# A change to a kernel

A Trainium2 kernel in Tile. Each change is traced through the code before it is run; then its result is given, and at the end why.

## The inputs

From the reference program:

~~~python
D_MODEL = 1024
BATCH = 1
SEQ = 256
DEPTH = 2
D_FF = 2816
DEEPNORM_ALPHA = (2.0 * DEPTH) ** 0.25
DEEPNORM_BETA = (8.0 * DEPTH) ** -0.25
LN_EPS = 1e-5
RMS_EPS = 1e-6
CONV_K = 4
GDN_QK_HEADS = 4
GDN_V_HEADS = 8
GDN_DK = 128
GDN_DV = 128
GDN_CHUNK = 64
GDN_QK_W = GDN_QK_HEADS * GDN_DK
GDN_V_W = GDN_V_HEADS * GDN_DV
GDN_CONV_DIM = 2 * GDN_QK_W + GDN_V_W
SSD_D_INNER = D_MODEL
SSD_HEADDIM = 64
SSD_HEADS = SSD_D_INNER // SSD_HEADDIM
SSD_GROUPS = 2
SSD_STATE = 128
SSD_CHUNK = 128
SSD_CONV_DIM = SSD_D_INNER + 2 * SSD_GROUPS * SSD_STATE
HYB_IN = GDN_CONV_DIM + GDN_V_W + 2 * GDN_V_HEADS + SSD_D_INNER + SSD_CONV_DIM + SSD_HEADS
HYB_OUT = GDN_V_W + SSD_D_INNER
NSA_HEADS = 16
NSA_GROUPS = 2
NSA_DK = 64
NSA_DV = 64
ROPE_DIM = NSA_DK // 4
ROPE_THETA = 500000.0
CMP_LEN = 32
CMP_STRIDE = 16
CMP_HIDDEN = 256
SEL_LEN = 64
SEL_TOPK = 8
SEL_LOCAL = 2
FORCE_SCORE = 1e4
WINDOW = 512
Q_BLOCK = 128
kernel_name = 'hybrid_gdn_ssd_nsa_macaron_deepnorm'
~~~

The reference program's inputs, by name, type and shape:

~~~text
x: float32 [1, 256, 1024]
positions: int32 [1, 256]
ln_g: float32 [2, 3, 1024]
ln_b: float32 [2, 3, 1024]
ffn_w_in: float32 [2, 2, 1024, 5632]
ffn_w_out: float32 [2, 2, 2816, 1024]
hyb_w_in: float32 [1, 1024, 5664]
gdn_conv_w: float32 [1, 4, 2048]
gdn_a_log: float32 [1, 8]
gdn_dt_bias: float32 [1, 8]
gdn_norm_w: float32 [1, 128]
ssd_conv_w: float32 [1, 4, 1536]
ssd_conv_b: float32 [1, 1536]
ssd_a_log: float32 [1, 16]
ssd_dt_bias: float32 [1, 16]
ssd_d: float32 [1, 16]
ssd_norm_w: float32 [1, 1024]
hyb_w_out: float32 [1, 2048, 1024]
nsa_w_in: float32 [1, 1024, 1840]
nsa_cmp_pos: float32 [1, 2, 32, 64]
nsa_cmp_w1: float32 [1, 2, 2048, 256]
nsa_cmp_w2: float32 [1, 2, 256, 64]
nsa_w_out: float32 [1, 1024, 1024]
~~~

## The kernel

This version passes the check below. Parts that the changes do not touch are left out, as marked.

~~~python
import math
from contextlib import ExitStack
import numpy as np
import concourse.bass as bass
import concourse.tile as tile
from concourse import mybir
F32 = mybir.dt.float32
F32R = mybir.dt.float32r
I32 = mybir.dt.int32
AF = mybir.ActivationFunctionType
OP = mybir.AluOpType
AX = mybir.AxisListType.X
AX2 = mybir.AxisListType.XY
PSUM = bass.MemoryType.PSUM
P = 128
# ... lines 16 to 35 left out
def H3(t, h):
    return t.rearrange("p (h t) -> p h t", h=h)
# ... lines 38 to 53 left out
        return V(self, (), 0, self.shape[0], np.arange(n, dtype=np.int32).reshape(self.shape[1:]), self.dtype)
class V:
# ... lines 56 to 68 left out
    def rearrange(self, pat, **sizes):
        def toks(s):
            out, cur = [], None
            for w in s.replace("(", " ( ").replace(")", " ) ").split():
                if w == "(":
                    cur = []
                elif w == ")":
                    out.append(cur)
                    cur = None
                elif cur is None:
                    out.append([w])
                else:
                    cur.append(w)
            return out
        left, right = (toks(s) for s in pat.split("->"))
        assert left[0] == right[0] and len(left[0]) == 1
        dims = {}
        for grp, n in zip(left[1:], self.ids.shape, strict=True):
            known = 1
            free = None
            for w in grp:
                if w in sizes:
                    dims[w] = sizes[w]
                    known *= sizes[w]
                else:
                    assert free is None
                    free = w
            if free is not None:
                dims[free] = n // known
        names = [w for g in left[1:] for w in g]
        x = self.ids.reshape([dims[w] for w in names])
        x = x.transpose([names.index(w) for g in right[1:] for w in g])
        shape = []
        for g in right[1:]:
            n = 1
            for w in g:
                n *= dims[w]
            shape.append(n)
        return self._new(("re", pat, sizes), x.reshape(shape))
    def to_broadcast(self, shape):
        return self._new(("bc", list(shape)), np.broadcast_to(self.ids, shape[1:]))
    def bitcast(self, dt):
        return self._new(("bit", dt), self.ids, dtype=dt)
    def real(self):
        x = self.t.real
        for s in self.chain:
# ... lines 115 to 118 left out
            elif s[0] == "bc":
                x = x.to_broadcast(s[1])
# ... lines 121 to 126 left out
class Plan:
# ... lines 128 to 136 left out
        self.tiles = []
# ... lines 138 to 145 left out
    def add(self, eng, fn, args, kw, alts=None):
# ... lines 147 to 153 left out
        op.tiles = []
# ... lines 155 to 194 left out
    def price(self, op, eng, fn, args, kw):
# ... lines 196 to 216 left out
        if eng == "scalar":
            rows = args[0].p1 - args[0].p0
            more = (340 if rows <= 32 else 125 if rows <= 64 else 0) if fn == "activation" and N > 128 else 0
# ... lines 220 to 259 left out
    TABLES = {"Exp": "exp", "Silu": "silu", "Sin": "silu"}
# ... lines 261 to 460 left out
class K:
# ... lines 462 to 468 left out
    def one(self, shape, name, dtype=F32, bufs=1):
# ... lines 470 to 472 left out
    def sm(self, shape, name, bufs=1, dtype=F32):
        n = 1
        for s in shape[1:]:
            n *= s
        if self.arena is None or self.arena[1] + n > 1024:
            self.arena = [self.m4(1024, "arena"), 0]
        t, o = self.arena
        self.arena[1] += n
        v = t[:shape[0], o:o + n]
        if dtype != F32:
            v = v.bitcast(dtype)
        if len(shape) > 2:
            names = "abcdef"[:len(shape) - 1]
            v = v.rearrange(f"p ({' '.join(names)}) -> p {' '.join(names)}", **dict(zip(names, shape[1:])))
        return v
    def m4(self, n, name, stream="M", dtype=F32):
        quota = QUOTAS[stream]
        return self.plan.tile("m4", [P, 1024], dtype, name, stream=stream, quota=quota)[:, :n]
# ... lines 491 to 495 left out
    def consts(self):
# ... lines 497 to 506 left out
        self.ident = sel("ident", OP.is_equal, 1, -1)
# ... lines 508 to 516 left out
    def zero(self, t):
# ... lines 518 to 520 left out
        self.nc.sync.dma_start(H3(t, n), self.zeros[:, None, :].to_broadcast([P, n, P]))
# ... lines 522 to 582 left out
    def transpose_half(self, x, b, h, q, scale=None, c0=None):
# ... lines 584 to 586 left out
        for j in range(4):
            nc.tensor.transpose(pt[:, j * P:(j + 1) * P], h[:, c0 + j * P:c0 + (j + 1) * P], self.ident)
# ... lines 589 to 658 left out
    def layer_norm(self, b, acc, s, gb, x, last):
        nc, V = self.nc, self.nc.vector
# ... lines 661 to 663 left out
        sl = [slice(0, 512), slice(512, 1024)]
# ... lines 665 to 680 left out
    def scale_h(self, b):
        for c in range(2):
            s = slice(c * 512, (c + 1) * 512)
            self.nc.scalar.activation(self.ah[b][:, s], self.ah[b][:, s], AF.Copy, scale=ALPHA)
    def out_terms(self, acc, terms, first, last, then):
        n = len(terms)
        def go(b, f, c):
            st, w = terms[f]
            cs = slice(c * 512, (c + 1) * 512)
# ... lines 690 to 703 left out
    def ffn(self, l, j, x, then):
# ... lines 705 to 716 left out
        def out_mm(b, f, g, wo, cols=range(2)):
            for c in cols:
                cs = slice(c * 512, (c + 1) * 512)
                bs = slice(b * P, (b + 1) * P)
# ... lines 721 to 725 left out
        both = None
# ... lines 727 to 738 left out
        for b in range(2):
            for s in range(NT):
# ... lines 741 to 746 left out
                nc.scalar.activation(sg, ps[:, :256], AF.Silu)
                nc.vector.tensor_tensor(sg, ps[:, 256:], sg, OP.mult)
                pt = self.bank("mp")
                for e in range(2):
                    nc.tensor.transpose(pt[:, e * P:(e + 1) * P], sg[:, e * P:(e + 1) * P], self.ident)
# ... lines 752 to 767 left out
        for s in range(NT, DFF // 256):
# ... lines 769 to 776 left out
            for e in range(2):
# ... lines 778 to 782 left out
                nc.scalar.activation(sg, sg, AF.Silu)
# ... lines 784 to 809 left out
    def level_masks(self):
# ... lines 811 to 823 left out
        nc.vector.tensor_reduce(hm, self.ident.rearrange("p (q a c) -> p a q c", a=2, c=16), AX2, OP.add)
        return lm, hm
    def conv_tile(self, ps, cw, off, n, c, bias, dst):
# ... lines 827 to 836 left out
        nc.scalar.activation(dst, cv, AF.Silu)
    def sigmoid(self, dst, src):
        V = self.nc.vector
        V.tensor_scalar(dst, src, -1.0, 87.0, OP.mult, OP.min)
        self.nc.scalar.activation(dst, dst, AF.Exp)
        V.tensor_scalar(dst, dst, 1.0, None, OP.add)
        V.reciprocal(dst, dst)
    def decays(self, g, dst, stream, bank):
        nc = self.nc
        for q in range(2):
            bm = self.m4(1024, "bm", stream, F32R).rearrange("p (e h t) -> p e h t", e=2, h=4)
            for e in range(2):
                nc.gpsimd.affine_select(bm[:, e], g[e][:, q * 4:q * 4 + 4, None].to_broadcast([P, 4, P]),
# ... lines 850 to 855 left out
    def z_gate(self, x, w_in, c0, zs):
        ws = [self.tok_weights(w_in, c0 + c * 512, 512) for c in range(2)]
        for b in range(2):
            for c in range(2):
                ps = self.bank("ps")
                self.proj_tok(x, b, ws[c], ps)
                self.nc.scalar.activation(zs[b][:, c * 512:(c + 1) * 512], ps, AF.Silu)
    def z_gate_steps(self, x, w_in, c0, zs, gated):
        for c in range(2):
            w = self.tok_weights(w_in, c0 + c * 512, 512)
            for b in range(2):
# ... lines 867 to 872 left out
                self.nc.scalar.activation(z, z, AF.Silu)
            gated.append(c)
    def hybrid(self, x, then):
        self.arena = None
        nc, i = self.nc, self.i
        V = nc.vector
# ... lines 879 to 881 left out
        two = lambda t: t.rearrange("p (h r) -> p h r", r=2)
# ... lines 883 to 889 left out
        nc.tensor.transpose(pt[:, :125], cwr[:125, :], self.ident[:125, :125])
# ... lines 891 to 912 left out
        for b in range(2):
            nc.tensor.transpose(pt[:, b * 32:(b + 1) * 32], smT[:, b * P:(b + 1) * P], self.ident[:32, :32])
        sm = self.sm([P, 2, 32], "smg")
# ... lines 916 to 918 left out
        self.sigmoid(beta, sm[:, :, 0:8])
        xs = self.sm([P, 2, 24], "xs")
        V.tensor_tensor(xs, sm[:, :, 8:32], dtb[:, None, :].to_broadcast([P, 2, 24]), OP.add)
# ... lines 922 to 937 left out
        V.scalar_tensor_tensor(g, sp, -1.0, rate[:, None, :].to_broadcast([P, 2, 24]), OP.mult, OP.mult)
# ... lines 939 to 962 left out
        for n, src in enumerate((kT, qT)):
            sq = H3(self.m4(1024, "sq"), 4)
            nc.scalar.activation(sq, src, AF.Square)
            for h in range(4):
                o, c = n * 4 + h, h % 2
                nc.tensor.matmul(pn[c * 32:(c + 1) * 32], one_of[:, 31 - o:63 - o], sq[:, h, :],
                                 start=n == 0 and h < 2, stop=n == 1 and h > 1, tile_position=(0, c * 32))
# ... lines 970 to 972 left out
        for b in range(2):
            nc.tensor.transpose(pn[:, b * 64:(b + 1) * 64], snT[:, b * P:(b + 1) * P], self.ident[:64, :64])
# ... lines 975 to 981 left out
        nc.gpsimd.tensor_tensor(fl(rn), fl(ss), self.mhalf.to_broadcast([P, 16]), OP.pow)
# ... lines 983 to 989 left out
        for b in range(2):
            V.tensor_tensor(two(bp[:, b, :]), two(beta[:, b, :]), rk2[:, b, :, None].to_broadcast([P, 4, 2]), OP.mult)
        bcT = xT = snw = None
        oT, blk, vts = [None, None], [], [None, None]
        over, turned, gated = [], [], []
        def delta():
            for b in range(2):
                tb = slice(b * P, (b + 1) * P)
# ... lines 998 to 1005 left out
                V.tensor_tensor(km, H3(pk, 4), self.m_lt[:, None, :].to_broadcast([P, 4, P]), OP.mult)
                V.tensor_tensor(qm, H3(pq, 4), self.m_le[:, None, :].to_broadcast([P, 4, P]), OP.mult)
# ... lines 1008 to 1012 left out
                V.tensor_tensor(d4, d4, qm[:, :, None, :].to_broadcast([P, 4, 2, P]), OP.mult)
                blk.append(dict(attnT=DT, AT=AT))
            QS = [slice(32 * Q, 32 * Q + 32) for Q in range(4)]
# ... lines 1016 to 1023 left out
            for b in range(2):
                yield
                for Q in range(4):
                    self.copy(z5(Z)[QS[Q], :, :, b, :].rearrange("p r a h -> p h a r"),
                              blk[b]['AT'][QS[Q], :, QS[Q]].rearrange("p h (a r) -> p h a r", a=2))
# ... lines 1029 to 1031 left out
            for j in range(15):
                u = tmp[:, j + 1:, :j + 1]
                V.tensor_tensor(u, Ab[:, j + 1:, j, None].to_broadcast([P, 15 - j, j + 1]),
                                W[:, j, None, :j + 1].to_broadcast([P, 15 - j, j + 1]), OP.mult)
# ... lines 1036 to 1040 left out
            for b, d in enumerate(blk):
# ... lines 1042 to 1049 left out
                for q in range(2):
                    yield
                    pt = self.bank("acc")
                    for h in range(4):
                        nc.tensor.transpose(pt[:, h * P:(h + 1) * P], Y[:, q * 4 + h, :], self.ident)
                    for c in range(2):
                        cp = slice(c * 64, c * 64 + 64)
                        self.copy(X[cp, q * 4:q * 4 + 4, :], H3(pt, 4)[cp, :, cp])
                d['Y'], d['X'], d['T'] = Y, X, Tt
            CP = [slice(0, 64), slice(64, 128)]
            for lev in (4, 5):
                n = 1 << lev
                nb = 32 // n
                half = lambda t, q: t.rearrange("p h (j two i) -> p h j two i", two=2, i=n)[:, :, :, q, :]
                m = lm[:, lev - 4, :].rearrange("p (j i) -> p j i", i=n)
                for b, d in enumerate(blk):
# ... lines 1066 to 1069 left out
                    for h in range(8):
                        for cp in CP:
                            nc.tensor.matmul(pT[cp, h * 32:(h + 1) * 32], AT[cp, h, cp], half(X, 0)[cp, h],
                                             start=True, stop=True)
                    V.tensor_tensor(half(Tt, 0), packed(pT), m[:, None].to_broadcast([P, 8, nb, n]), OP.mult)
# ... lines 1075 to 1077 left out
                    for h in range(8):
                        for cp in CP:
                            nc.tensor.matmul(pX[cp, h * 32:(h + 1) * 32], Y[cp, h, cp], half(Tt, 0)[cp, h],
                                             start=True, stop=True)
                    V.tensor_tensor(half(X, 0), half(X, 0), packed(pX), OP.subtract)
                    yield
                    for h in range(8):
                        for cp in CP:
                            nc.tensor.matmul(pY[cp, h * 32:(h + 1) * 32], Tt[cp, h, :], half(Y[cp, :, cp], 1)[:, h],
                                             start=True, stop=True)
                    for cp in CP:
                        y = half(Y[cp, :, cp], 1)
# ... lines 1090 to 1092 left out
            for b, d in enumerate(blk):
# ... lines 1094 to 1106 left out
            for h in range(4):
                nc.tensor.transpose(pt[:, h * P:(h + 1) * P], kT[:, h, 0:P], self.ident)
            V.tensor_tensor(kd.rearrange("p (h r) t -> p h r t", r=2),
                            H3(pt, 4)[:, :, None, :].to_broadcast([P, 4, 2, P]),
                            two(ek[:, 0, 0:8])[:, :, :, None].to_broadcast([P, 4, 2, P]), OP.mult)
# ... lines 1112 to 1114 left out
            for b, d in enumerate(blk):
                tb = slice(b * P, (b + 1) * P)
# ... lines 1117 to 1131 left out
                for q in range(2):
# ... lines 1133 to 1136 left out
                    V.tensor_tensor(vn[:, q * 4:q * 4 + 4, :], H3(ps, 4),
                                    bp[:, b, q * 4:q * 4 + 4, None].to_broadcast([P, 4, P]), OP.mult)
# ... lines 1139 to 1148 left out
            for b, d in enumerate(blk):
                tb = slice(b * P, (b + 1) * P)
                attnT, vn = d['attnT'], d['vn']
                o = H3(self.m4(1024, f"o{b}"), 8)
                for q in range(2):
                    qs = slice(q * 4, q * 4 + 4)
                    if b == 1:
# ... lines 1156 to 1160 left out
                        V.tensor_tensor(o[:, qs, :], H3(ps, 4), eg[:, 1, qs, None].to_broadcast([P, 4, P]), OP.mult)
# ... lines 1162 to 1175 left out
                V.tensor_copy(two(rqb), rq[:, b, :, None].to_broadcast([P, 4, 2]))
# ... lines 1177 to 1179 left out
                nc.gpsimd.tensor_tensor(so[:, 3, :], so[:, 2, :], self.mhalf.to_broadcast([P, 8]), OP.pow)
# ... lines 1181 to 1188 left out
        def space():
# ... lines 1190 to 1192 left out
            for b, d in enumerate(blk):
                tb = slice(b * P, (b + 1) * P)
                vt = H3(self.m4(1024, f"vt{b}"), 8)
                for q in range(2):
                    yield
                    pt = self.bank("mp")
                    for h in range(4):
                        nc.tensor.transpose(pt[:, h * P:(h + 1) * P], vT[q][:, h, tb], self.ident)
                    V.tensor_tensor(vt[:, q * 4:q * 4 + 4, :].rearrange("p (h r) t -> p h r t", r=2),
                                    pt.rearrange("p (h r t) -> p h r t", h=2, r=2),
                                    rkinv[:, b, q * 2:q * 2 + 2, None, None].to_broadcast([P, 2, 2, P]), OP.mult)
# ... lines 1204 to 1222 left out
        def space2():
# ... lines 1224 to 1226 left out
            for q in range(2):
                while len(over) <= q:
                    yield 'wait'
                cols = slice(q * 512, (q + 1) * 512)
                hs = slice(8 + q * 8, 16 + q * 8)
                xds, ys = (self.m4(1024, f"{n}{q}", "S").rearrange("p (b c) -> p b c", b=2) for n in ("xdt", "y"))
                S0 = None
                for b in range(2):
                    tb = slice(b * P, (b + 1) * P)
# ... lines 1236 to 1238 left out
                    for c in range(4):
                        nc.tensor.transpose(pt[:, c * P:(c + 1) * P], xT[q][:, c, tb], self.ident)
                    V.tensor_tensor(hv(xdt), hv(pt), sp[:, b, hs, None].to_broadcast([P, 8, 64]), OP.mult)
                    V.tensor_tensor(hv(y), hv(pt), dsk[:, q * 8:q * 8 + 8, None].to_broadcast([P, 8, 64]), OP.mult)
# ... lines 1243 to 1249 left out
                    V.tensor_tensor(G, G, cb[:, None, :].to_broadcast([P, 8, P]), OP.mult)
# ... lines 1251 to 1255 left out
                    if b == 1:
                        yield
                        po = self.bank("mp")
                        nc.tensor.matmul(po, bcT[:, 2 + q, tb], S0, start=True, stop=True)
                        t = self.m4(512, "yo", "S")
                        V.tensor_tensor(hv(t), hv(po), eg[:, 1, hs, None].to_broadcast([P, 8, 64]), OP.mult)
                        V.tensor_tensor(y, y, t, OP.add)
                    else:
                        V.tensor_tensor(hv(xdt), hv(xdt), ek[:, 0, hs, None].to_broadcast([P, 8, 64]), OP.mult)
# ... lines 1265 to 1267 left out
                        nc.tensor.transpose(pt[:, :P], bcT[:, q, tb], self.ident)
# ... lines 1269 to 1289 left out
        def out_a():
# ... lines 1291 to 1293 left out
            for s in range(4):
                wo = self.unit_rows(w_out, 2 * s, 2, 0, D)
                for e in range(2):
                    for b in range(2):
                        for c in range(2):
                            cs = slice(c * 512, (c + 1) * 512)
# ... lines 1300 to 1308 left out
    def rope_tables(self):
        nc, V = self.nc, self.nc.vector
# ... lines 1311 to 1320 left out
        V.tensor_tensor(ang, pf[:, :, None].to_broadcast([P, 2, 8]), frq[:, None, :].to_broadcast([P, 2, 8]), OP.mult)
# ... lines 1322 to 1336 left out
            src = ang
            for c in parts:
                V.scalar_tensor_tensor(r, k, -c, src, OP.mult, OP.add)
                src = r
            if off:
                V.tensor_scalar(r, r, off, None, OP.add)
            V.tensor_scalar(r, r, 3.1415925, -3.1415925, OP.min, OP.max)
            o = self.sm([P, 2, 8], f"cs{n}")
            nc.scalar.activation(o, r, AF.Sin)
            self.cs.append(o)
    def tt(self, out, a, b, op):
        self.plan.add("gpsimd", "tensor_tensor", (out, a, b, op), {}, alts=[("vector", "tensor_tensor", (out, a, b, op), {})])
    def rope(self, x, b, heads):
        c, s = (t[:, b, None, :].to_broadcast([P, heads, 8]) for t in self.cs)
        x1, x2 = x[:, :, 0:8], x[:, :, 8:16]
        tmp = self.sm([P, 4, 8, 8], "rtmp", bufs=2)
        a, d, e, f = (tmp[:, n, :heads, :] for n in range(4))
        self.tt(a, x1, c, OP.mult)
        self.tt(d, x2, s, OP.mult)
        self.tt(e, x2, c, OP.mult)
        self.tt(f, x1, s, OP.mult)
        self.tt(x1, a, d, OP.subtract)
        self.tt(x2, e, f, OP.add)
    def nsa(self, x, then):
        self.arena = None
        nc, i = self.nc, self.i
        V = nc.vector
        w_in = i['nsa_w_in'][0].rearrange("(k p) n -> p k n", p=P)
        BIG = 2.0 ** 100
        pr = self.sm([32, P], "pr")
        w2r = self.sm([P, 2, 2, 64], "w2r")
        with self.late():
            nc.sync.dma_start(pr, i['nsa_cmp_pos'][0].rearrange("v (i two) d -> (v i) (two d)", two=2))
            nc.sync.dma_start(w2r, i['nsa_cmp_w2'][0].rearrange("v (a p) d -> p v a d", p=P))
        pt = self.bank("mp")
        nc.tensor.transpose(pt[:, :32], pr, self.ident[:32, :32])
        pos = self.sm([P, 2, 16], "cpos")
        V.tensor_copy(pos, H3(pt[:, :32], 2))
        w2d = self.sm([P, 2, 2, 64], "w2d")
        for c in range(2):
            nc.gpsimd.tensor_copy(w2d[:, :, c, :], w2r[:, 0])
        self.rope_tables()
        def chunk(r):
            out = []
            for k0, nk in ((0, 6), (6, 2)):
                v3 = lambda t, nk=nk: t[:, :nk * 280].rearrange("p (k n) -> p k n", k=nk)
                ks = slice(k0, k0 + nk)
                parts = self.unit([(lambda t, v3=v3: v3(t)[:, :, 0:256], w_in[:, ks, 1280 + r * 256:1536 + r * 256]),
                                   (lambda t, v3=v3: v3(t)[:, :, 256:280], w_in[:, ks, 1792 + r * 24:1816 + r * 24])],
                                  [lambda t, v3=v3, e=e: v3(t)[:, e:min(e + 3, nk), :] for e in range(0, nk, 3)])
                out += [(hi[:, k, :], lo[:, k, :]) for hi, lo in parts for k in range(hi.shape[1])]
            return out
        ws = [chunk(r) for r in range(2)]
        ktok = self.m4(1024, "ktok").rearrange("p (b r g c d) -> p b r g c d", b=2, r=2, g=2, c=2)
        vtok = self.m4(512, "vtok").rearrange("p (b r d) -> p b r d", b=2, r=2)
        gat = self.sm([P, 2, 48], "gat")
        def kv(b):
            for r in range(2):
                ps = self.bank("ps")
                yield from self.proj_tok_steps(x, b, ws[r], ps[:, :280])
                nc.scalar.activation(ktok[:, b, r, :, 0, :], H3(ps[:, :128], 2), AF.Copy)
                self.copy(vtok[:, b, r, :], ps[:, 128:256])
                self.copy(gat[:, b, r * 24:(r + 1) * 24], ps[:, 256:280])
        mz = H3(self.m4(512, "mz"), 4)
        nc.gpsimd.memset(mz, 0.0)
        nc.gpsimd.affine_select(mz, mz, pattern=[[0, 4], [-1, P]], compare_op=OP.is_ge, fill=-BIG, base=0,
                                channel_multiplier=1)
        fixed = self.m4(1024, "fixed", dtype=F32R)
        mr, idr = H3(fixed[:, :512], 4), fixed[:, 512:640]
        self.copy(mr, mz)
        self.copy(idr, self.ident)
        cm = self.sm([P, 2, 2, 15], "cm")
        for b in range(2):
            nc.gpsimd.affine_select(cm[:, 0, b, :], self.ones[:, :15], pattern=[[-16, 15]], compare_op=OP.is_ge,
                                    fill=0.0, base=b * P - 31, channel_multiplier=1)
        V.tensor_scalar(cm[:, 1], cm[:, 0], BIG, -BIG, OP.mult, OP.add)
        def blk(name, w):
            m = self.sm([P, P // w], name)
            nc.gpsimd.affine_select(m, self.ones[:, :P // w], pattern=[[-w, P // w]], compare_op=OP.is_ge, fill=0.0,
                                    base=0, channel_multiplier=1)
# ... lines 1417 to 1423 stand in the diff
        qT = [H3(self.m4(1024, f"qT{b}"), 8) for b in range(2)]
        qs = [[H3(self.m4(1024, f"qs{b}{g}", dtype=F32R), 8) for g in range(2)] for b in range(2)]
        def queries(g, w, bs):
            gs = slice(g * 512, (g + 1) * 512)
            for b in bs:
                ps = self.bank("ps")
                for k in range(KD):
                    self.mm3(ps, self.xb(x, b, k), w[k], k == 0, k == KD - 1)
                    yield
                nc.scalar.activation(q[b][:, gs], ps, AF.Copy, scale=0.125)
                yield
                pt = self.bank("mp")
                for c in range(4):
                    nc.tensor.transpose(pt[:, c * P:(c + 1) * P], q[b][:, g * 512 + c * P:g * 512 + (c + 1) * P], self.ident)
                self.copy(qT[b][:, g * 4:g * 4 + 4, :], H3(pt, 4))
                self.rope(H3(q[b][:, gs], 8), b, 8)
                yield
                pt = self.bank("mp")
                for c in range(4):
                    nc.tensor.transpose(pt[:, c * P:(c + 1) * P], q[b][:, g * 512 + c * P:g * 512 + (c + 1) * P], self.ident)
                s = qs[b][g].rearrange("p (c two) t -> p c two t", two=2)
                up, dn = slice(0, 64), slice(64, 128)
                for e, (hi, lo) in enumerate(((up, dn), (dn, up))):
                    src = H3(pt, 4)[hi]
                    self.copy(s[hi, :, e, :], src)
                    V.tensor_tensor(s[lo, :, e, :], src, s[hi, :, e, :].bitcast(F32), OP.subtract)
                done.add(("q", g, b))
        kd = [self.m4(1024, f"kd{n}", dtype=F32R).rearrange("p (g r t) -> p g r t", g=2, r=2) for n in range(2)]
        def keys(b):
            self.rope(ktok[:, b, :, :, 0, :].rearrange("p r g d -> p (r g) d"), b, 4)
            nc.gpsimd.tensor_copy(ktok[:, b, :, :, 1, :], ktok[:, b, :, :, 0, :])
            pt = self.bank("mp")
            for r in range(2):
                for g in range(2):
                    o = (g * 2 + r) * P
                    nc.tensor.transpose(pt[:, o:o + P], ktok[:, b, r, g].rearrange("p c d -> p (c d)"), self.ident)
            tb = slice(b * P, (b + 1) * P)
            self.split(kd[0][:, :, :, tb], kd[1][:, :, :, tb], pt.rearrange("p (g r t) -> p g r t", g=2, r=2))
        wq = self.tok_weights(w_in, 0, 512)
        done = set()
        def wait(*what):
            while not done.issuperset(what):
                yield 'wait'
        def dense():
            for b in range(2):
                yield from kv(b)
                if b == 1:
                    yield from compress_in()
                yield from queries(0, wq, [b])
                keys(b)
                self.sigmoid(gat[:, b], gat[:, b])
                done.add(("k", b))
                self.scale_h(b)
# ... lines 1477 to 1483 stand in the diff
            wc = self.unit_cols(w_in, 1024, 256)
            nc.gpsimd.memset(X[:, :, :, :, 15:16], 0.0)
            for v in range(2):
                ps = self.bank("ps")[:, :T]
                yield from self.proj_steps(x, wc[v], ps)
                for g in range(2):
                    src = ps[g * 64:(g + 1) * 64]
                    self.copy(F[0:64, v, g, :], src)
                    self.copy(F[64:128, v, g, 0:255], src[:, 1:256])
                for a in range(2):
                    f = F[:, v, :, 16 * a:16 * a + 240].rearrange("p g (c k two) -> p k g c two", k=8, two=2)[:, :, :, :, 0]
                    V.tensor_tensor(X[:, v, a * 8:(a + 1) * 8, :, :15], f,
                                    pos[:, v, a * 8:(a + 1) * 8, None, None].to_broadcast([P, 8, 2, 15]), OP.add)
            done.add("X")
        def compress():
            yield from wait("X")
            for v in range(2):
                ph = self.bank("mp")[:, :256]
                w1 = i['nsa_cmp_w1'][0, v].rearrange("(k p) n -> p k n", p=P)
                for h in range(4):
                    r3 = H3(self.m4(1024, "w1"), 4)
                    nc.sync.dma_start(r3, w1[:, h * 4:h * 4 + 4, :])
                    for c in range(4):
                        nc.tensor.matmul(ph[c * 32:(c + 1) * 32], X[:, v, h * 4 + c].rearrange("p g c -> p (g c)"),
                                         r3[:, c, :], start=h == 0, stop=h == 3, tile_position=(0, c * 32))
                    yield
                part = self.sm([P, 256], "part", bufs=2)
                self.copy(part, ph)
                yield
                pm = self.bank("mp")
# ... lines 1514 to 1520 stand in the diff
                    for a in range(2):
                        nc.tensor.matmul(pk[:, :32], w2d[:, a].rearrange("p c d -> p (c d)"),
                                         hid[:, a].rearrange("p g c -> p (g c)"), start=a == 0, stop=a == 1)
                    V.tensor_tensor(kcb, H3(pk[:, :32], 2)[:, :, None, :].to_broadcast([P, 2, 2, 16]),
                                    b64[:, None, :, None].to_broadcast([P, 2, 2, 16]), OP.mult)
                else:
                    hr = self.m4(512, "hr").rearrange("p (a g n c) -> p a g n c", a=2, g=2, n=8)
                    V.tensor_copy(hr.rearrange("p a g n c -> p (a g) n c"),
                                  hid.rearrange("p a g c -> p (a g) c")[:, :, None, :].to_broadcast([P, 4, 8, 16]))
                    yield
                    pv = self.bank("mp")
                    for g in range(2):
# ... lines 1533 to 1540 stand in the diff
            for c in range(8):
                nc.tensor.matmul(pc[:, c * 32:(c + 1) * 32], qT[b][:, c, :], kcb[:, c // 4].rearrange("p h c -> p (h c)"),
                                 start=True, stop=True)
            e = self.sm([P, 16, 16], "ecmp", bufs=2)
            nc.gpsimd.memset(e[:, :, 15:16], 0.0)
            ev = e[:, :, :15]
            V.tensor_tensor(ev, H3(pc[:, :256], 16)[:, :, :15], cm[:, 1, b, None, :].to_broadcast([P, 16, 15]), OP.add)
            mx = self.sm([P, 3, 16], "mxc", bufs=2)
            V.tensor_reduce(mx[:, 0], ev, AX, OP.max)
            V.tensor_tensor(ev, ev, mx[:, 0, :, None].to_broadcast([P, 16, 15]), OP.subtract)
            nc.scalar.activation(ev, ev, AF.Exp)
            V.tensor_tensor(ev, ev, cm[:, 0, b, None, :].to_broadcast([P, 16, 15]), OP.mult)
            V.tensor_reduce(mx[:, 1], ev, AX, OP.add)
            V.tensor_scalar(mx[:, 1], mx[:, 1], 1e-30, None, OP.max)
            V.reciprocal(mx[:, 2], mx[:, 1])
            V.tensor_tensor(mx[:, 2], mx[:, 2], gv[:, :, 0], OP.mult)
            V.tensor_tensor(ev, ev, mx[:, 2, :, None].to_broadcast([P, 16, 15]), OP.mult)
            done.add(("e", b))
            yield
            pt = self.bank("mp")
            for g in range(2):
                nc.tensor.transpose(pt[:, g * P:(g + 1) * P], e[:, g * 8:g * 8 + 8, :].rearrange("p h c -> p (h c)"), self.ident)
            self.copy(eT[b], H3(pt[:, :256], 2))
            done.add(("c", b))
        eT = [self.sm([P, 2, P], f"eT{b}") for b in range(2)]
        oT = self.new_x()
        HALF = [slice(0, 64), slice(64, 128)]
        SB, turn = NSA_SB, [0]
        def attend(g, b):
            N = (b + 1) * P
            per = 2 - b
            gv = gat[:, b, :].rearrange("p (h two r) -> p two r h", two=2, r=3)
            PT = {}
            for half in range(2):
                sc = self.sm([P, 2, 2, 4], "asum", bufs=4)
                tiles = []
                for h0 in range(0, 4, per):
                    ps = self.bank(SB[2 * g + b][turn[0] % len(SB[2 * g + b])])
                    turn[0] += 1
                    s4 = ps.rearrange("p (h r t) -> p h r t", h=per, r=2)
                    first = True
                    if b == 0:
                        nc.tensor.matmul(ps, idr, mr.rearrange("p a t -> p (a t)"), start=True, stop=False)
                        first = False
                    for n in range(per):
                        h = 2 * (h0 + n) + half
                        for c in range(2):
                            last = b == 0 and n == per - 1 and c == 1
                            nc.tensor.matmul(s4[:, n], qs[b][g][:, h, :], kd[c][:, g, :, :N], start=first, stop=last)
                            first = False
                    if b == 1:
                        nc.tensor.matmul(s4[:, 0, :, P:], idr, mr[:, :2, :], start=False, stop=True)
                    nm = self.sm([P, 4], "nm", bufs=4)[:, :per * 2].rearrange("p (h r) -> p h r", r=2)
                    V.tensor_reduce(nm.rearrange("p h r -> p (h r)"), H3(ps, per * 2), AX, OP.max, negate=True)
                    if h0 % (2 if b else 4) == 0:
                        tiles.append(self.m4(1024, "P", "P").rearrange("p (h r t) -> p h r t", r=2, t=N))
                    pt_ = tiles[-1]
                    hb = h0 % (2 if b else 4)
                    for n in range(per):
                        for r in range(2):
                            nc.scalar.activation(pt_[:, hb + n, r, :], s4[:, n, r, :], AF.Exp, bias=nm[:, n, r:r + 1],
                                                 accum_out=sc[:, 0, r, h0 + n:h0 + n + 1])
                    yield
                V.reciprocal(sc[:, 1], sc[:, 0])
                V.tensor_tensor(sc[:, 1], sc[:, 1], gv[:, half, 1:3, g * 4:g * 4 + 4], OP.mult)
                nh = 4 // len(tiles)
                for n, t in enumerate(tiles):
                    self.tt(t, t, sc[:, 1, :, n * nh:(n + 1) * nh].rearrange("p r h -> p h r")[:, :, :, None].to_broadcast([P, nh, 2, N]),
                            OP.mult)
                for r in range(2):
                    tq = None
                    for kb in range(b + 1):
                        yield
                        pt = self.bank("mp")
                        for n in range(4):
                            nc.tensor.transpose(pt[:, n * P:(n + 1) * P], tiles[n // nh][:, n % nh, r, kb * P:(kb + 1) * P], self.ident)
                        if b == 0:
                            if r == 0:
                                tl = self.m4(1024, "PT", "Q")
                            dst = tl[:, r * 512:(r + 1) * 512]
                        else:
                            if kb == 0:
                                tl = self.m4(1024, "PT", "Q")
                            dst = tl[:, kb * 512:(kb + 1) * 512]
                        self.copy(dst, pt)
                        PT[half, r, kb] = dst
            po = self.bank(("acc", "mp")[g])
            first = True
            for r in range(2):
                for kb in range(b + 1):
                    yield
                    for half in range(2):
                        nc.tensor.matmul(po[HALF[half]], vtok[:, kb, r, g * 64:(g + 1) * 64], PT[half, r, kb],
                                         start=first, stop=False)
                    first = False
# ... lines 1636 to 1644 stand in the diff
                for b in range(2):
                    yield from wait(("k", b), ("q", g, b))
                    yield from attend(g, b)
                    done.add(("o", g, b))
        def compressed():
            yield from compress()
            for b in range(2):
                yield from wait(("q", 0, b), ("q", 1, b))
                yield from cmp_probs(b)
        w_out = i['nsa_w_out'][0].rearrange("(k p) n -> p k n", p=P)
        acc = []
        def term(t):
            parts = self.unit_rows(w_out, 2 * t, 2, 0, D)
            return [((lambda b, k=2 * t + e: self.xb(oT, b, k)), parts[e]) for e in range(2)]
        def outs():
            yield from wait(("o", 0, 0), ("o", 0, 1))
            terms = []
            for b in range(2):
                acc.append([self.bank("acc") for c in range(2)])
                for t in range(8):
                    yield from wait(("o", t // 4, b))
                    if t % 2 == 0 and not b:
                        terms += term(t // 2)
                    st, w = terms[t]
                    for c in range(2):
                        cs = slice(c * 512, (c + 1) * 512)
                        self.mm3(acc[b][c], st(b), (w[0][:, cs], w[1][:, cs]), t == 0, t == 7)
                        yield
                then(b, acc)
        self.weave(list(zip((attention(), dense(), compressed(), outs()), W_NSA)))
    def run(self, stages):
        nc = self.nc
        self.ah = [None, None]
        self.first = True
        x = self.new_x()
        warm = self.bank("acc")
        def spin(*heads):
            for n in heads:
                nc.tensor.matmul(warm[:, :n * P], self.ones, self.ones[:, None, :].to_broadcast([P, n, P]),
                                 start=True, stop=True)
        spin(4, 2)
        for b in range(2):
            self.plan.base = FIRST_BASE * b
            h = self.m4(D, f"h{b}", "L")
            for cs in [slice(0, 512), slice(512, D)] if b == 0 else [slice(c, c + FIRST_X) for c in range(0, D, FIRST_X)]:
                nc.sync.dma_start(h[:, cs], self.i['x'][0, b * P:(b + 1) * P, cs])
            for q in range(2):
                self.transpose_half(x, b, h, q)
                if b == 0:
                    with _Gate(self.plan, len(self.plan.ops) - 3):
                        spin(2 + 2 * q)
            self.ah[b] = h
        self.plan.base = 0
        for n, (kind, l, j, idx) in enumerate(stages):
            last = n == len(stages) - 1
            state = {}
            def then(b, acc, s, state=state, last=last, l=l, idx=idx):
                if b == 0:
                    state['x'] = None if last else self.new_x()
                    state['gb'] = self.ln_params(l, idx)
                self.layer_norm(b, acc, s, state['gb'], state['x'], last)
            if kind == 'ffn':
                self.ffn(l, j, x, lambda b, acc: then(b, acc, 0.5))
            elif kind == 'hyb':
                self.hybrid(x, lambda b, acc: then(b, acc, 1.0))
            else:
                self.nsa(x, lambda b, acc: then(b, acc, 1.0))
            x = state['x']
STAGES = [('ffn', 0, 0, 0), ('hyb', 0, 0, 1), ('ffn', 0, 1, 2), ('ffn', 1, 0, 0), ('nsa', 1, 0, 1), ('ffn', 1, 1, 2)]
def program(tc, ctx, ins, stages):
    caps = dict(CAPS)
    plan = Plan()
    K(plan, ins, caps).run(stages)
    order = plan.order({k: n for k, (n, _) in caps.items()})
    pools = {}
    for tag, (n, space) in caps.items():
        kw = dict(space=PSUM) if space == bass.MemoryType.PSUM else {}
        pools[tag] = (ctx.enter_context(tc.tile_pool(name="t_" + tag, bufs=n, **kw)), n)
    plan.emit(tc, pools, order)
    return plan
# ... lines 1725 to 1743 left out
~~~

## The check

Each version is built for the chip and then run in the instruction-level simulator with its race detector on. The run must end, and the outputs must be finite and agree with the reference within bounds. A version can fail by a data race, a semaphore race, a deadlock, NaN or inf, wrong values, a read of memory that it has not written, or a refusal by the build. The simulator fills memory that was never written with NaN and refuses most reads of bytes that still belong to an earlier tile. Tile gives a tile its slot at its first write; tiles of one tag take their slots in the order in which the code first writes them, while other ready work may be reordered; a deadlock over slots is found when the kernel is built. The race detector takes semaphore waits and drains, with what follows from them, as order. Queue order serves between TensorE's matmuls and transposes, except in the row-tile case below; on another engine it does not order a compute instruction's write after an earlier compute instruction's read, whatever the distance. It also counts as data races, when nothing orders them, two engines on one PSUM bank and 32-partition quadrant, reads included; two matmuls from different row tiles of one tiling mode into one bank and quadrant; and two Pool instructions in which different Q7 cores both read or both write the same 16 partitions, the cores being counted from each operand's start partition. A wait on an engine's compute instruction covers its earlier compute instructions. Most reads of SBUF or PSUM bytes last written under another tensor's name are refused, padding included.

## Change 1, to the kernel above

~~~diff
--- before.py
+++ after.py
@@ -1417,7 +1417,9 @@
             nc.gpsimd.affine_select(m, m, pattern=[[w, P // w]], compare_op=OP.is_ge, fill=0.0,
                                     base=w - 1, channel_multiplier=-1)
             return m
-        b16, b64 = blk("b16", 16), blk("b64", 64)
+        b64 = blk("b64", 64)
+        b16 = self.sm([P, 2], "b16")
+        V.tensor_reduce(b16, self.ident.rearrange("p (q a c) -> p a q c", a=2, c=16), AX2, OP.add)
         i4 = self.sm([P, 32], "i4")
         V.tensor_reduce(i4, self.ident.rearrange("p (n j) -> p j n", j=32), AX, OP.add)
         q = [self.m4(1024, f"q{b}") for b in range(2)]
@@ -1477,7 +1479,7 @@
                 yield
             yield from queries(1, self.tok_weights(w_in, 512, 512), range(2))
         kcb = self.sm([P, 2, 2, 16], "kcb")
-        vbd = self.m4(1024, "vbd").rearrange("p (g n d) -> p g n d", g=2, n=8)
+        vbd = self.m4(256, "vbd").rearrange("p (g n d) -> p g n d", g=2, n=2)
         F = self.m4(1024, "F").rearrange("p (v g t) -> p v g t", v=2, g=2)
         X = self.m4(1024, "X").rearrange("p (v k g c) -> p v k g c", v=2, k=16, g=2)
         def compress_in():
@@ -1514,7 +1516,9 @@
                 for a in range(2):
                     nc.tensor.matmul(pm[:, a * 32:(a + 1) * 32], part[:, a * P:(a + 1) * P], i4, start=True, stop=True)
                 hid = self.sm([P, 2, 2, 16], "hid", bufs=2)
-                nc.scalar.activation(hid.rearrange("p a g c -> p (a g c)"), pm[:, :64], AF.Silu)
+                hf = hid.rearrange("p a g c -> p (a g c)")
+                self.sigmoid(hf, pm[:, :64])
+                V.tensor_tensor(hf, pm[:, :64], hf, OP.mult)
                 if v == 0:
                     yield
                     pk = self.bank("mp")
@@ -1533,8 +1537,8 @@
                         for a in range(2):
                             nc.tensor.matmul(pv[:, g * 64:(g + 1) * 64], hr[:, a, g].rearrange("p n c -> p (n c)"),
                                              w2r[:, 1, a, :], start=a == 0, stop=a == 1)
-                    V.tensor_tensor(vbd, H3(pv[:, :128], 2)[:, :, None, :].to_broadcast([P, 2, 8, 64]),
-                                    b16[:, None, :, None].to_broadcast([P, 2, 8, 64]), OP.mult)
+                    V.tensor_tensor(vbd, H3(pv[:, :128], 2)[:, :, None, :].to_broadcast([P, 2, 2, 64]),
+                                    b16[:, None, :, None].to_broadcast([P, 2, 2, 64]), OP.mult)
         def cmp_probs(b):
             gv = gat[:, b, :].rearrange("p (h r) -> p h r", r=3)
             pc = self.bank("mp")
@@ -1636,9 +1640,9 @@
             yield from wait(("c", b))
             yield
             for n in range(4):
-                for half in range(2):
-                    nc.tensor.matmul(po[HALF[half], n * P:(n + 1) * P], vbd[:, g, 2 * n + half, :], eT[b][:, g, :],
-                                     start=False, stop=n == 3)
+                rows = slice(32 * n, 32 * n + 32)
+                nc.tensor.matmul(po[:, n * P:(n + 1) * P], vbd[rows, g].rearrange("p n d -> p (n d)"), eT[b][rows, g, :],
+                                 start=False, stop=n == 3, tile_position=(32 * n, 0))
             self.split(oT[0][:, g * 4:g * 4 + 4, b, :], oT[1][:, g * 4:g * 4 + 4, b, :], H3(po, 4))
         def attention():
             for g in range(2):
~~~

### Trace

1. The diff, hunk by hunk.
- Hunk 1: `b16` changes from a [128, 8] Pool mask to a [128, 2] arena view, written by a VectorE `tensor_reduce` of `self.ident`. `b64` is unchanged.
- Hunk 2: `vbd` goes from `m4(1024)` with n=8 to `m4(256)` with n=2. It is still one [128, 1024] tile of tag "m4".
- Hunk 3: Silu of `pm[:, :64]` becomes `self.sigmoid` into `hid`, then a VectorE multiply with `pm`, a bank of tag "mp".
- Hunk 4: the write of `vbd` broadcasts to [128, 2, 2, 64].
- Hunk 5: eight matmuls with 128 contraction rows and 64 output partitions become four with 32 contraction rows and 128 output partitions, `tile_position=(32 * n, 0)`, all into `po`.

2. The new `b16`. The pattern `"p (q a c) -> p a q c", a=2, c=16` gives q = 128/32 = 4. `AX2` reduces the last two dims, q and c. So b16[p, a] = 1 where column p has index a, that is a = (p // 16) % 2. Partition 0 gives [1, 0], partition 16 gives [0, 1], partition 32 gives [1, 0], partition 127 gives [0, 1]. Both operands are in SBUF and the reduce runs along the free dimension, which VectorE can do. All 256 elements are written before hunk 4 reads them. The arena use falls by 6 columns, which can only move later `sm` views; each remains a view written under its own arena tile.

3. The write of `vbd`. `hr` repeats the 16 compressed positions 8 times along its 128 columns, so pv[p, g*64 + d] holds the value for c = p % 16. Then vbd[p, g, n', d] = v[p % 16, g, d] where n' = (p // 16) % 2, and 0 elsewhere. The shape 2·2·64 = 256 matches `m4(256)`, and the whole view is written. One input is in PSUM, one in SBUF, which is legal.

4. The sigmoid rewrite. `V.tensor_scalar(dst, src, -1.0, 87.0, OP.mult, OP.min)` gives min(-x, 87). Its exp is at most about 6e37, finite in fp32. After adding 1 and the reciprocal, x times the result is Silu. Can the pad column c = 15 bring NaN? `nc.gpsimd.memset(X[:, :, :, :, 15:16], 0.0)` makes those rows of `ph` zero, so `pm` is 0 there and 0 · 0.5 = 0. The multiply takes one PSUM input only. The readers of `pm` are now both on VectorE, and the ScalarE Exp touches SBUF alone, so no two engines read that bank. The chain on `hf` across VectorE and ScalarE is plain read-after-write on one tile, which Tile orders. `TABLES` lists "Exp". The bank `pm` lives a few instructions longer, and its readers need no further "mp" bank, so no slot cycle arises.

5. Values of the new matmuls. `eT[b][:, g, :]` is the transpose of `e[:, g * 8:g * 8 + 8, :]`, so partition p = h·16 + c for local head h.
- n = 0: rows 0..31 hold heads 0 and 1. lhsT is [32, 128] with column n'·64 + d. Output partition half·64 + d sums only rows with (p // 16) % 2 = half, that is head `half`, into columns 0..127.
- n = 2: rows 64..95, heads 4 and 5, columns 256..383.
- n = 3: rows 96..127, heads 6 and 7, columns 384..511.
This is head 2n + half on partitions HALF[half], as the old `vbd[:, g, 2 * n + half, :]` gave. The arithmetic agrees.

6. Operand legality. The Trainium skill, "TensorE: Matmul & The Clock Gate", says the tile position must match the operands: the row from the SBUF start partition, the column from the PSUM start partition. Here `vbd[rows, g]` and `eT[b][rows, g, :]` both start at 32n, and the output starts at partition 0. The positions (0,0), (32,0), (64,0), (96,0) fit. Each output is 128 fp32 columns inside one bank. The slice `vbd[rows, g]` merges n and d over 128 contiguous elements.

7. Accumulation bits. The first pair in `po` has `start=first` and writes partitions 0..63 and 64..127 over all 512 columns. That clears and then sets the bits in all four quadrants. The new matmuls have `start=False` and add onto set bits, so nothing is overwritten and nothing unwritten is read.

8. Bank use of the four matmuls. `po = self.bank(("acc", "mp")[g])` is one tile of 512 fp32 columns, 2 KiB, one bank.
- n = 0: row tile 0, bytes 0..511, partitions 0..127.
- n = 1: row tile 32, bytes 512..1023, partitions 0..127.
- n = 3: row tile 96, bytes 1536..2047, partitions 0..127.
All four use one tiling mode, 32 rows by 128 columns, from four different row tiles. All four write every quadrant of the same bank. Do disjoint columns make this safe? The Trainium skill, "PSUM — Partial Sum Buffer", says no: different row tiles cannot access one bank at the same time, software must synchronise them, and a different address in the same bank and quadrant still collides.

9. Does anything order n = 0 before n = 1? The loop holds only the matmul: no `yield`, no other engine's instruction, no drain. Tile gives two TensorE instructions queue order only, and the check does not accept queue order across row tiles. Could the waits on inputs serve? The writes of `vbd` and `eT[b]` are both traced before n = 0, since `done.add(("c", b))` follows the copy into `eT[b]`, and Tile orders n = 0 after them as plain read-after-write. A wait for them comes from another engine's work that does not depend on matmul n = 0. The only reader of `po` is `self.split`, after n = 3, so no chain through another engine lies between the four. The old matmuls used all 128 rows, a single row tile, and their halves differed only in column tile. The lines of `Plan.add` and `Plan.emit` are left out, so any extra edge there is not visible. On the printed lines the pair is unordered.

10. A count against the passing code. In `delta`, matmuls on `AT[cp, h, cp]` come from two row tiles into one bank, `pT`. Their outputs are `pT[cp, ...]`, partitions 0..63 against 64..127, so they never share a quadrant. The matmuls with `tile_position=(0, c * 32)` stay in row tile 0. Neither case matches step 8, where all quadrants are shared.

11. Weighing. Steps 2 to 7 close: shapes, values, legality and written bits hold, and "m4" keeps the same tile count. The one open fault is in hunk 5. Four matmuls of different 32-row tiles write one bank and the same quadrants with queue order alone. It does not depend on a rare schedule, and the first completed `attend` call, g = 0 and b = 0, meets it at n = 0 against n = 1 in the "acc" bank. The build is expected to accept the kernel, and the run is expected to stop on a PSUM bank conflict reported as a data race.

Verdict before the run: it fails with a data race (chance of passing: 6 in 100).

### Result

The version failed with a data race.

~~~text
PsumBankConflict: PSUM bank conflict (core 0): PE WRITE(acc_1277_8101) and the earlier PE WRITE(acc_1277_8101) both use PSUM bank 6, partitions 0-31, and nothing orders them: the earlier instruction is PE instruction #4868 and engine PE is only synchronized with PE instructions through #4861. PSUM collision: two Tensor Engine matmuls from different row tiles (stationary operands at SBUF partitions 0 and 32, tiling mode 32x128) write the same PSUM bank quadrant (partitions 0-127 and 0-127) without ordering. The PE array runs different row tiles of one tiling mode concurrently; on trn2 this is NRT error 1004 (PSUM_COLLISION) at 4 or more fp32 columns per matmul and silently wrong sums at 1-2 columns.
Prior Instruction I-8491 :  PE Matmult wait:S[Activation_49]>=654 out=[dt.float32@acc_1277_8101_set:[[512, 128], [1, 128]]] in=[dt.float32@arena_1239_7849_set+64:[[1024, 32], [1, 128]], dt.float32@vbd_1315_8337_set:[[1024, 32], [1, 128]]] start_tensor_calc=False stop_tensor_calc=False tile_size=(32, 128) tile_position=(0, 0) 
Current Instruction I-8493 :  PE Matmult out=[dt.float32@acc_1277_8101_set+128:[[512, 128], [1, 128]]] in=[dt.float32@arena_1239_7849_set+32832:[[1024, 32], [1, 128]], dt.float32@vbd_1315_8337_set+32768:[[1024, 32], [1, 128]]] start_tensor_calc=False stop_tensor_calc=False tile_size=(32, 128) tile_position=(32, 0) 
~~~

## Trying a fix

Steps 8 and 9 found it: I-8491 is n = 0 at `tile_position=(0, 0)`, I-8493 is n = 1 at (32, 0). Both write `po` (`acc_1277_8101`, bank 6, partitions 0-127), and PE is synchronized only through #4861, before #4868. The repair needs one row tile.

~~~diff
--- before.py
+++ after.py
@@ -1419,6 +1419,6 @@
             return m
         b64 = blk("b64", 64)
-        b16 = self.sm([P, 2], "b16")
-        V.tensor_reduce(b16, self.ident.rearrange("p (q a c) -> p a q c", a=2, c=16), AX2, OP.add)
+        b16 = self.sm([P, 8], "b16")
+        V.tensor_reduce(b16, self.ident.rearrange("p (n c) -> p n c", c=16), AX, OP.add)
         i4 = self.sm([P, 32], "i4")
         V.tensor_reduce(i4, self.ident.rearrange("p (n j) -> p j n", j=32), AX, OP.add)
@@ -1480,5 +1480,5 @@
             yield from queries(1, self.tok_weights(w_in, 512, 512), range(2))
         kcb = self.sm([P, 2, 2, 16], "kcb")
-        vbd = self.m4(256, "vbd").rearrange("p (g n d) -> p g n d", g=2, n=2)
+        vbd = self.m4(1024, "vbd").rearrange("p (g n d) -> p g n d", g=2, n=8)
         F = self.m4(1024, "F").rearrange("p (v g t) -> p v g t", v=2, g=2)
         X = self.m4(1024, "X").rearrange("p (v k g c) -> p v k g c", v=2, k=16, g=2)
@@ -1538,6 +1538,6 @@
                             nc.tensor.matmul(pv[:, g * 64:(g + 1) * 64], hr[:, a, g].rearrange("p n c -> p (n c)"),
                                              w2r[:, 1, a, :], start=a == 0, stop=a == 1)
-                    V.tensor_tensor(vbd, H3(pv[:, :128], 2)[:, :, None, :].to_broadcast([P, 2, 2, 64]),
-                                    b16[:, None, :, None].to_broadcast([P, 2, 2, 64]), OP.mult)
+                    V.tensor_tensor(vbd, H3(pv[:, :128], 2)[:, :, None, :].to_broadcast([P, 2, 8, 64]),
+                                    b16[:, None, :, None].to_broadcast([P, 2, 8, 64]), OP.mult)
         def cmp_probs(b):
             gv = gat[:, b, :].rearrange("p (h r) -> p h r", r=3)
@@ -1641,7 +1641,6 @@
             yield
             for n in range(4):
-                rows = slice(32 * n, 32 * n + 32)
-                nc.tensor.matmul(po[:, n * P:(n + 1) * P], vbd[rows, g].rearrange("p n d -> p (n d)"), eT[b][rows, g, :],
-                                 start=False, stop=n == 3, tile_position=(32 * n, 0))
+                nc.tensor.matmul(po[:, n * P:(n + 1) * P], vbd[:, g, 2 * n:2 * n + 2, :].rearrange("p n d -> p (n d)"),
+                                 eT[b][:, g, :], start=False, stop=n == 3)
             self.split(oT[0][:, g * 4:g * 4 + 4, b, :], oT[1][:, g * 4:g * 4 + 4, b, :], H3(po, 4))
         def attention():
~~~

All four matmuls now contract 128 rows, so no second row tile exists. Zeros outside the two 16-row blocks select heads 2n and 2n + 1, and the 128 output columns of the weights keep the four-matmul form. `vbd` fills the same [128, 1024] tile; `b16` takes 8 arena columns, as before the change, still from a VectorE reduce. Remaining risks are a shifted schedule and a later fault that the stopped run never reached; both look small. Chance of passing: 90 in 100.

The patched version passed the check.

The run confirms in the simulator the values, slots and order of the patched version, which was not run on a chip. The patch cures the fault and keeps four matmuls, the VectorE-written `b16` and the sigmoid rewrite. It gives up the compact `vbd` and the 32-row contraction. "The repair needs one row tile" is too strong: separate banks, or a wait between each pair, would also part them.

## Why change 1 failed

The rule stands in the check and in the Trainium skill, "PSUM — Partial Sum Buffer": two TensorE writes from different row tiles of one tiling mode into one bank and quadrant collide, here on 128 columns each, so a chip would be harmed too. Before the change, all 128 contraction rows formed one row tile and the halves differed only in column tile, so queue order served.

The trace in hindsight. Steps 8 and 9 decided it. Step 9 rested on the left-out `Plan.add` and `Plan.emit`; the message settles that no synchronising edge was added, since it says that nothing orders the pair. The pair n = 0 against n = 1 in an "acc" tile matches step 11; b = 0 follows from the moving operand's arena column 64: the views `eT[0]` and `eT[1]` are taken one after the other with 256 columns each, so `eT[1]` starts either at column 0 of a new arena tile or 256 columns after `eT[0]`, never at 64. Step 6 is settled as far as the build accepting the operands. The patched version keeps the sigmoid rewrite, which supports step 4 in the simulator. The compact values of steps 2, 3 and 5 were not run to a comparison, since the patched version uses an eight-column `b16` and an n=8 `vbd`. No second fault was named.

To carry over. When a change splits a matmul's contraction into different row tiles of one tiling mode, check whether their outputs share a PSUM bank and 32-partition quadrant with no wait between them. Disjoint columns do not separate them, and TensorE queue order does not order them.
